# A change to a kernel

A Trainium2 kernel in raw Bass. Each change is traced through the code before it is run; then its result is given, and at the end why.

## The inputs

From the reference program:

~~~python
D_MODEL = 1024
BATCH = 1
SEQ = 256
DEPTH = 1
D_MIX = D_MODEL
N_MIXERS = 4
GROUP_W = D_MIX // N_MIXERS
HEAD_DIM = 64
N_HEADS_GROUP = GROUP_W // HEAD_DIM
QK_SCALE = HEAD_DIM ** -0.5
POOL_WINDOWS = (2, 4, 8, 16)
POOL_CH = GROUP_W // len(POOL_WINDOWS)
MAX_WINDOW = 16
RWKV_DECAY_LORA = 64
RWKV_A_LORA = 64
RWKV_GATE_LORA = 128
RWKV_COLS = 3 * GROUP_W + RWKV_DECAY_LORA + RWKV_A_LORA + RWKV_GATE_LORA
RWKV_GN_EPS = 64e-5
GLA_GATE_LORA = 16
GLA_GATE_TAU = 16.0
GLA_COLS = 4 * GROUP_W + GLA_GATE_LORA
CHUNK = 64
D_IN = GROUP_W + 4 * GROUP_W + RWKV_COLS + GLA_COLS
D_FF = 2816
NORM_EPS = 1e-6
GATE_FLOOR = 1e-30
DEPTH_2 = 2
N_A = DEPTH_2 // 2
N_B = DEPTH_2 - N_A
LRU_WIDTH = D_MODEL
LRU_BLOCKS = 4
LRU_BW = LRU_WIDTH // LRU_BLOCKS
CONV_W = 4
LRU_C = 8.0
N_HEADS = 16
D_ATTN = N_HEADS * HEAD_DIM
Q_BLOCK = 128
EPS = 1e-6
_drawn_inputs = setup_inputs
def setup_inputs(seed=0):
    out = dict(first_inputs(seed))
    for name, value in second_inputs(seed + 1).items():
        if name != "x":
            out[name + "_2"] = value
    return out
def setup_inputs(seed=0):
    import zlib
    import numpy as np
    out = dict(_drawn_inputs(seed))
    spreads = {}
    factors = {'pool_b': 8.0,
     'rwkv_k_k': 4.322,
     'rwkv_ln_b': 8.0,
     'ffn1_norm_2': 8.0,
     'mix_norm_2': 4.854,
     'a_b_r_2': 8.0,
     'a_b_i_2': 8.0,
     'kv_norm_2': 14.572,
     'k_norm_2': 25.503,
     'q_norm_2': 24.534,
     'ffn2_norm_2': 8.0,
     'a_conv_b_2': 2.989}
    for name, (base, spread) in spreads.items():
        noise = np.random.default_rng([zlib.crc32(name.encode()), seed]).standard_normal(out[name].shape)
        drawn = base * np.exp(spread * noise) if base else spread * noise
        out[name] = __import__('jax').numpy.asarray(drawn.astype(out[name].dtype))
    for name, factor in factors.items():
        out[name] = (out[name] * factor).astype(out[name].dtype)
    return out
~~~

## The kernel

This version passes the check below. Parts that the changes do not touch are left out, as marked.

~~~python
import concourse.bass as bass
from concourse import mybir
from contextlib import ExitStack
import math
F32 = mybir.dt.float32
F32R = mybir.dt.float32r
U32 = mybir.dt.uint32
ALU = mybir.AluOpType
ACT = mybir.ActivationFunctionType
P = 128
SEQ = 256
D = 1024
KD = D // P
TB = SEQ // P
G = 256
FF = 2816
NFC = FF // P
HD = 64
QK_SCALE = HD ** -0.5
NORM_EPS = 1e-6
# ... lines 21 to 23 left out
CHUNK = 64
NCH = SEQ // CHUNK
LRU_C = 8.0
MASKED_OUT = -1e30
RING = 6
VERSIONS = 10
BLK = 1024
# ... lines 31 to 36 left out
HALF = D // 2
NEAR = HALF // P
PAIR = 2 * P
# ... lines 40 to 45 left out
GROUPS = [(0, 1, 2, 3), (4, 5, 6, 7), (8, 9, 10, 11), (12, 13, 14, 15), (16, 17, 18, 19), (20, 21)]
# ... lines 47 to 61 left out
RAW_ROWS = {"lru_out": 4, "attn_out": 2}
def plan_blocks():
    first, stored, kinds, at = {}, {}, [], 0
    def add(phase, names, in_hbm=None):
        nonlocal at
        first[phase], stored[phase] = len(kinds), at
        kinds.extend(names)
        at += in_hbm or len(names)
# ... lines 70 to 73 left out
    add("ffn_c", ffn_kinds(), 3 * NFC)
    add("lru_in", ["split_in"] * 8)
# ... lines 76 to 84 stand in the diff
FIRST, STORED, KINDS, NBLK = plan_blocks()
DVE_SPLITS = (0, 1, 2, 3, 5)
BEHIND_ROWS = {"ffn_b": "mix_out", "ffn_d": "lru_out", "ffn_f": "attn_out"}
# ... lines 88 to 92 left out
Y_BEFORE = {"mix_out": 0, "lru_out": Y_SPLIT[0], "attn_out": Y_SPLIT[0] + Y_SPLIT[1]}
# ... lines 94 to 107 left out
    at, out = 0, {}
# ... lines 109 to 112 left out
CONST_AT, NCONST = const_offsets()
FIRST_CONSTS = sum(CONST_AT["all_ones"])
def tile_bank(i, spare):
    if i < 4:
        return 4 + i
# ... lines 118 to 124 stand in the diff
    return i
def lru_branch_block(i):
    return FIRST["lru_mid"] + LRU_ORDER.index(4 + i)
MIX_IN_ORDER = (25, 26, 21, 22, 19, 20, 23, 24) + tuple(range(9)) + (17, 18) + tuple(range(9, 17))
MIX_BANKS = (6, 7, 0, 1, 6, 7, 0, 1) + (6, 7) * 10
def mix_taken_before(p):
    earlier = [i for i in range(p) if MIX_BANKS[i] == MIX_BANKS[p]]
# ... lines 132 to 137 stand in the diff
    return n % RING
def nth(n):
    return n // RING + 1
def is_split(n):
    return KINDS[n] not in ("in", "lru", "rows")
def columns_of(n):
    return HALF if KINDS[n] in ("near", "far_short") else BLK
SPLITS_SO_FAR = [sum(is_split(m) for m in range(n % RING, n + 1, RING)) for n in range(NRING)]
def nth_split(n):
    return SPLITS_SO_FAR[n]
# ... lines 148 to 155 left out
class Chain:
    def __init__(self, engine, sem):
        self.engine, self.sem, self.count = engine, sem, 0
    def __call__(self, ins):
        ins.then_inc(self.sem, 1)
        self.count += 1
        self.engine.wait_ge(self.sem, self.count)
def build(nc, x_in, blocks, consts, out):
    ctx = ExitStack()
    with ctx:
        def sb(name, shape, dt=F32):
            return ctx.enter_context(nc.sbuf_tensor(name, shape, dt))
        def sem(name):
            return ctx.enter_context(nc.semaphore(name))
        raw = sb("raw", [P, RING, BLK])
        splits_at = nc.sbuf_base
        w_hi = sb("w_hi", [P, RING, BLK], F32R)
        w_lo = sb("w_lo", [P, RING, BLK], F32R)
        x = sb("x", [P, KD, SEQ])
        xn_at = nc.sbuf_base
        xn = sb("xn", [P, KD, 2, SEQ], F32R)
# ... lines 177 to 179 left out
        kv_in = nc.alloc_sbuf_tensor_at("kv_in", [P, KD, 2, SEQ], F32R, offset=kv_at)
# ... lines 181 to 184 left out
        cst = sb("cst", [P, NCONST])
        rstd = sb("rstd", [P, SEQ])
        rms = sb("rms", [P, SEQ])
        rstd_col = sb("rstd_col", [P, TB])
# ... lines 189 to 193 left out
        ps = ctx.enter_context(nc.psum_tensor("ps", [P, 8, 512], F32))
        HID = NFC * 2 * SEQ
        gate_up = arena[:, HID:HID + 2 * SEQ].rearrange("p (a b) -> p a b", a=2)
        gs = arena[:, HID + 2 * SEQ:HID + 3 * SEQ]
        squares_sum = arena[:, HID + 3 * SEQ:HID + 5 * SEQ]
# ... lines 199 to 203 left out
        def const(name, i=None, width=1):
            at, w = CONST_AT[name]
            if i is None:
                return cst[:, at:at + w]
            return cst[:, at + i * width:at + (i + 1) * width]
        arrived = [sem(f"arrived{s}") for s in range(RING)]
        hi_ready = [sem(f"hi_ready{s}") for s in range(RING)]
        lo_ready = [sem(f"lo_ready{s}") for s in range(RING)]
        used = [sem(f"used{s}") for s in range(RING)]
# ... lines 213 to 222 left out
        sum_ready = sem("sum_ready")
        total_ready = sem("total_ready")
        rms_ready = sem("rms_ready")
        first_rstd_ready = sem("first_rstd_ready")
        scaled_ready = sem("scaled_ready")
        rstd_ready = sem("rstd_ready")
        xn_hi_ready = sem("xn_hi_ready")
        xn_lo_ready = sem("xn_lo_ready")
# ... lines 231 to 237 left out
        dve_chain = sem("dve_chain")
# ... lines 239 to 251 left out
        def carve(at, *shape, of=None):
            size = 1
            for d in shape:
                size *= d
            piece = (arena if of is None else of)[:, at:at + size]
            if len(shape) == 2:
                return piece.rearrange("p (a b) -> p a b", a=shape[0])
            if len(shape) == 3:
                return piece.rearrange("p (a b c) -> p a b c", a=shape[0], b=shape[1])
            return piece
        def over(ap, n):
            return ap.unsqueeze(1).broadcast_to([ap.shape[0], n, ap.shape[1]])
        def flat(ap):
            return ap.rearrange("p a b -> p (a b)")
        def pair(b, n=8):
            return ps[:, b:b + 2, :].rearrange("p b (m s) -> p (b m) s", m=n // 2)
        def bank(b, n=2):
            return ps[:, b, :].rearrange("p (m s) -> p m s", m=n)
# ... lines 270 to 307 left out
        l_t, inv, inv_t, lak_t = (carve(2048 + 512 * i, 8, CHUNK, of=in_xn) for i in range(4))
# ... lines 309 to 311 left out
        state = [None] + [carve(4104 + 128 * i, 2, HD, of=in_splits) for i in range(3)]
# ... lines 313 to 315 left out
        ev = {name: sem(name) for name in (
            "proj_out gla_z gla_abs gla_ln gla_min gla_decay vt_done vt_out gla_qk sc_done sc_out o_done o_sq "
            "on_done on_root y_ready y_made y_hi y_lo lb_exp fn_done pool_ready pool_done folds "
            "qk_made qk_done qk_out far_out "
            "rw_mixed rw_lora_in rw_lora rw_iclr rw_rate rw_scan rw_cum rw_inv rw_g rw_kk_sq rw_kk_n rw_kk_max rw_kk_rn "
            "rw_dec rw_v rw_bonus_in rw_bonus rw_bonus_out rw_tok rw_tok_out rw_mat rw_mat_out rw_y rw_ym rw_z rw_z_out "
            "rw_lv rw_lv_out rw_wt rw_wt_out rw_ut rw_ut_out rw_u rw_u_out rw_st rw_st_out rw_o rw_o_out rw_mean rw_dev "
            "rw_var rw_gn_root").split()}
        def need(engine, name, value):
            engine.wait_ge(ev[name], value)
# ... lines 326 to 330 left out
        lru_a = carve(8216, KD, SEQ)
        lru_i = carve(10264, KD, SEQ)
# ... lines 333 to 341 stand in the diff
        stick = [carve(4096 + 768 * i, 6, P) for i in range(2)]
        pass_on = [carve(5632 + 774 * i, 6, P + 1) for i in range(2)]
        left = carve(7180, 6, P + 1)
        row_end = carve(11026, 6, P + 1)
        weights = [carve(7954 + 768 * i, 6, P) for i in range(2)]
# ... lines 347 to 356 stand in the diff
            sp.dma_start(cst[:, 0:FIRST_CONSTS], consts[:, 0:FIRST_CONSTS]).then_inc(gains_loaded, 16)
            sp.dma_start(raw[:, 0, :], blocks[0, :, :]).then_inc(arrived[0], 16)
            for a in range(4):
                sp.dma_start(x[:, 2 * a:2 * a + 2, :], x_in[:, 2 * a:2 * a + 2, :]).then_inc(x_loaded[a], 16)
            sp.dma_start(raw[:, 1, 0:HALF], blocks[1, :, 0:HALF]).then_inc(half_loaded, 16)
            sp.dma_start(raw[:, 1, HALF:], blocks[1, :, HALF:]).then_inc(arrived[1], 16)
            for n in range(2, RING):
                sp.dma_start(raw[:, n, :], blocks[n, :, :]).then_inc(arrived[n], 16)
            sp.dma_start(cst[:, FIRST_CONSTS:], consts[:, FIRST_CONSTS:]).then_inc(const_loaded, 16)
            def load(n, phase):
                before = n - RING
                if is_split(before):
                    sp.wait_ge(lo_ready[slot(n)], nth_split(before))
                else:
                    sp.wait_ge(used[slot(n)], nth(before))
                at, h0 = n - FIRST[phase], STORED[phase]
# ... lines 373 to 378 left out
                if KINDS[n] == "near":
                    c = NFC - 1 if at == NEAR_LAST else (at - 2 * LEAD) // 3 if at < near_block(FFN_STEPS) else at - near_block(FFN_STEPS) + FFN_STEPS
                    sp.dma_start(raw[:, slot(n), 0:HALF], blocks[h0 + stored_down(c), :, 0:HALF])\
                        .then_inc(arrived[slot(n)], 16)
                elif KINDS[n].startswith("far"):
                    i = 0 if at < NEAR_LAST else at - NEAR_LAST
                    group = GROUPS[i % len(GROUPS)]
                    start, stop = h0 + stored_down(group[0]), h0 + stored_down(group[-1]) + 1
                    cols = slice(HALF + PAIR * (i // len(GROUPS)), HALF + PAIR * (i // len(GROUPS) + 1))
# ... lines 388 to 393 stand in the diff
            for phase in ORDER:
                for n in range(max(FIRST[phase], RING), LAST[phase]):
                    load(n, phase)
            for a in range(4):
                sp.wait_ge(x_ready, 4 * (VERSIONS - 1) + a + 1)
                sp.dma_start(out[:, 2 * a:2 * a + 2, :], x[:, 2 * a:2 * a + 2, :]).then_inc(stored, 16)
            sp.wait_ge(stored, 16 * 4)
        @block.gpsimd
        def _(pool):
            def lo(n):
                pool.wait_ge(hi_ready[slot(n)], nth_split(n))
# ... lines 405 to 408 left out
                ins.then_inc(lo_ready[slot(n)], 1)
            def low_pieces(n, first):
# ... lines 411 to 414 left out
                ins.then_inc(lo_ready[slot(n)], 1)
            chain = Chain(pool, pool_chain)
            def mixer_tables():
                pool.wait_ge(const_loaded, 16)
                pool.wait_ge(rstd_ready, 2)
# ... lines 420 to 480 left out
        def _(act):
            chain = Chain(act, act_chain)
            state = {"next": 0, "norms": 0, "taken": 0}
            end = NRING
            def hi(n):
# ... lines 486 to 488 left out
                cols = slice(0, columns_of(n))
                nc.scalar.activation(w_hi[:, slot(n), cols], raw[:, slot(n), cols], ACT.Copy)\
                    .then_inc(hi_ready[slot(n)], 1)
            def hi_until(n):
                while state["next"] <= min(n, end - 1):
                    if is_split(state["next"]):
                        hi(state["next"])
                    state["next"] += 1
            def preload(func):
                chain(nc.scalar.activation(table[:, 0:4], table[:, 4:8], func))
            def norm(version, gains, then=ACT.Silu, after=None, behind=None):
                for a in range(4):
# ... lines 501 to 514 left out
                    nc.scalar.activation(squares(a, gains), pair_of_x(a), ACT.Square).then_inc(sq_ready, 1)
                    if version == 0:
                        hi_until(a + 1)
                preload(ACT.Sqrt)
# ... lines 519 to 524 stand in the diff
                if gains == "both":
                    act.wait_ge(scaled_ready, 1)
                    nc.scalar.activation(rms[:, :], scaled, ACT.Sqrt, scale=1.0 / D, bias=eps_squared[:, :]).then_inc(rms_ready, 1)
# ... lines 528 to 530 left out
                else:
                    nc.scalar.activation(rms[:, :], ps[:, 3, 0:SEQ], ACT.Sqrt, scale=1.0 / D, bias=const("norm_eps"))\
                        .then_inc(rms_ready, 1)
                if then:
                    preload(then)
            def norm_behind_rows(version, phase, gains):
                n0 = FIRST[phase]
                def square(a):
                    nc.scalar.activation(squares(a, gains), pair_of_x(a), ACT.Square).then_inc(sq_ready, 1)
# ... lines 540 to 549 left out
                act.wait_ge(total_ready, state["norms"])
                nc.scalar.activation(rms[:, :], ps[:, 3, 0:SEQ], ACT.Sqrt, scale=1.0 / D, bias=const("norm_eps"))\
                    .then_inc(rms_ready, 1)
# ... lines 553 to 675 left out
            def lru():
# ... lines 677 to 705 left out
                def gelu(half):
                    need(act, "lru_z", half + 1)
                    fours = slice(4 * half, 4 * half + 4)
                    nc.scalar.activation(gelu_z[:, fours, :], gelu_z[:, fours, :], ACT.Sigmoid,
                                         scale=2 * math.sqrt(2 / math.pi)).then_inc(ev["lru_gelu"], 1)
# ... lines 711 to 742 left out
                for i in range(RAW_ROWS["lru_out"], KD):
                    if i == KD - 1:
                        hi_until(FIRST["ffn_d"])
                    y_high("lru_out", lru_gate, i, "y_ready")
                hi_until(FIRST["ffn_d"] + 4)
# ... lines 748 to 792 stand in the diff
                    need(act, "at_z", c + 1)
                    z = ps[:, 2 * (c % 2):2 * (c % 2) + 2, 0:3 * P].rearrange("p b (m s) -> p b m s", m=3)
                    if c >= 2:
                        need(act, "at_w", c - 1)
                    for out_ap, scale in ((stick[c % 2][:, :, :], QK_SCALE), (pass_on[c % 2][:, :, 0:P], -QK_SCALE)):
                        ins = nc.scalar.activation(out_ap.rearrange("p (b m) s -> p b m s", b=2), z, ACT.Sigmoid, scale=scale)
                    ins.then_inc(ev["at_sig"], 1)
# ... lines 800 to 820 stand in the diff
                    y_high("attn_out", y, i, "at_y")
                hi_until(out_rows + 5)
                output(KD - 1)
# ... lines 824 to 831 left out
            steps = [
# ... lines 833 to 849 left out
        def _(v):
            chain = Chain(v, dve_chain)
            x_tiles, xn_tiles, sums_done, norms, roots = [0], [0], [0], [0], [0]
            def lo(n):
                v.wait_ge(hi_ready[slot(n)], nth_split(n))
                cols = slice(0, columns_of(n))
# ... lines 856 to 859 left out
            def low_halves(gains, a):
                for k in (2 * a, 2 * a + 1):
                    xn_tiles[0] += 1
                    v.wait_ge(xn_hi_ready, xn_tiles[0])
                    halves = halves_of(gains)
# ... lines 865 to 885 left out
                def add(a):
                    if a < 3:
                        v.wait_ge(acc_done, 3 * sums_done[0] + a + 1)
                    else:
                        v.wait_ge(used[slot(LAST[rows] - 1)], nth(LAST[rows] - 1))
                    nc.vector.scalar_tensor_tensor(pair_of_x(a), ps[:, a, :], scale, pair_of_x(a), ALU.mult, ALU.add)\
                        .then_inc(x_ready, 1)
                    x_tiles[0] += 1
                    v.wait_ge(x_ready, x_tiles[0])
# ... lines 895 to 932 left out
                def reciprocal(out_ap):
                    roots[0] += 1
                    v.wait_ge(rms_ready, roots[0])
                    return nc.vector.reciprocal(out_ap, rms[:, :])
# ... lines 937 to 974 left out
            def end_ffn(n0, scale, gains):
# ... lines 976 to 978 left out
                def add(a):
                    last = n0 + (near_block(NFC - 1), near_block(NFC - 1), far_block(5), far_block(11))[a]
                    b = (0, 2, 4, 0)[a]
                    v.wait_ge(used[slot(last)], nth(last))
                    of_x = x[:, 2 * a:2 * a + 2, :]
                    chain(nc.vector.scalar_tensor_tensor(of_x, ps[:, b:b + 2, 0:SEQ], scale, of_x, ALU.mult, ALU.add))
                    nc.vector.scalar_tensor_tensor(of_x, ps[:, b:b + 2, SEQ:], scale, of_x, ALU.mult, ALU.add)\
                        .then_inc(x_ready, 1)
                    x_tiles[0] += 1
                    v.wait_ge(x_ready, x_tiles[0])
# ... lines 989 to 1001 left out
                far_lo(10)
                add(2)
# ... lines 1004 to 1011 stand in the diff
                    chain(nc.vector.reciprocal(first_rstd, first_rstd))
                    return
# ... lines 1014 to 1019 left out
            def signal(ins, name):
                ins.then_inc(ev[name], 1)
                sent[name] = sent.get(name, 0) + 1
                v.wait_ge(ev[name], sent[name])
            sent = {}
            tt = nc.vector.tensor_tensor
            stt = nc.vector.scalar_tensor_tensor
            tsc = nc.vector.tensor_scalar
            def take(n, b, dst, scale=None):
                v.wait_ge(used[slot(n)], nth(n))
                src = ps[0:dst.shape[0], b, 0:SEQ]
                by = rstd[0:dst.shape[0], :]
                if scale is None:
                    ins = tt(dst, src, by, ALU.mult)
                else:
                    ins = stt(dst, src, scale, by, ALU.mult, ALU.mult)
                signal(ins, "proj_out")
# ... lines 1037 to 1316 left out
            def lru():
# ... lines 1318 to 1336 left out
                halves = [slice(0, 4), slice(4, 8)]
# ... lines 1338 to 1387 left out
                    if i > 4:
                        y_low("lru_out", lru_gate, i - 1)
# ... lines 1390 to 1419 stand in the diff
                    chain(nc.vector.memset(buf[:, :, P:], 0.0))
                    for j in range(2):
# ... lines 1422 to 1426 left out
                nc.vector.tensor_copy(mask_ident, const("ident"))
                for m in range(2):
# ... lines 1429 to 1467 stand in the diff
                    y_low("attn_out", y, i)
                lo(FIRST["attn_out"] + 5)
# ... lines 1470 to 1484 left out
            steps = [
# ... lines 1486 to 1500 left out
        def _(pe):
# ... lines 1502 to 1513 left out
            def feature_tiles(tiles, after_norm=None, between=None, in_halves=False):
                for k in range(KD):
                    if after_norm is not None:
                        pe.wait_ge(xn_lo_ready, KD * SPLIT_NORMS.index(after_norm) + k + 1)
                    for n, b in tiles:
# ... lines 1519 to 1522 left out
                        wh, wl = (w[:, slot(n), k * P:k * P + P] for w in (w_hi, w_lo))
# ... lines 1524 to 1563 left out
                        ins = nc.tensor.matmul(ps[:, 3, at:at + SEQ], const("all_ones"), of[:, half * SEQ:half * SEQ + SEQ],
                                               start=half == 0 and at == 0, stop=half == halves - 1 and of is parts[-1][0])
# ... lines 1566 to 1687 left out
                        ins = nc.tensor.transpose(bank(b)[:, t, c * P:c * P + P], src[:, c, t * P:t * P + P], const("ident"))
# ... lines 1689 to 1713 left out
            def projections(n0, norm, total, spare):
                before = taken[0]
                taken[0] += total
                together = 2 if norm == "g_lru" else 4
                todo = iter(range(together, total))
                def products(tiles, **when):
                    if norm in DIRECT_GAINS:
                        direct_tiles(tiles, **when)
                    else:
                        head_tiles(tiles, kv_in if norm == "g_kv" else xn, **when)
                products([(n0 + i, ps[:, 4 + i, 0:SEQ]) for i in range(together)], after_norm=norm,
                         between=(3, total_squares) if together == 4 else (KD - 2, lambda: total_squares(2)))
                def tile(count=1):
                    for _ in range(count):
                        i = next(todo)
                        if tile_before(i, spare):
                            need(pe, "proj_out", before + tile_before(i, spare))
                        if tile_bank(i, spare) == 3:
                            pe.wait_ge(rstd_ready, norms[0])
                        products([(n0 + i, ps[:, tile_bank(i, spare), 0:SEQ])])
                return tile
# ... lines 1735 to 1742 left out
            def mixer_one():
                n0 = FIRST["mix_in"]
                order = iter(range(2, 27))
                def tile(count=1):
                    for _ in range(count):
                        p = next(order)
                        if mix_taken_before(p):
                            need(pe, "proj_out", mix_taken_before(p))
                        direct_tiles([(n0 + p, ps[:, MIX_BANKS[p], 0:SEQ])])
# ... lines 1752 to 1930 left out
                for closes, lhs, rhs in ((False, u, mrb_t), (True, v_tok, mrk_t)):
                    for t in range(TB):
                        for c in range(2):
                            for e in range(2):
                                for j in range(2):
                                    own, cols = slice(CHUNK * e, CHUNK * e + CHUNK), slice(c * P + HD * j, c * P + HD * j + HD)
# ... lines 1937 to 1956 left out
            def lru():
                before = taken[0]
                projections(FIRST["lru_in"], "g_lru", KD, LRU_SPARE)(KD - 2)
                def gates(b):
                    n = lru_gates_block(b)
                    need(pe, "lru_xc", 2 * b + 2)
                    pe.wait_ge(arrived[slot(n)], 16 * nth(n))
                    for half in range(2):
                        i = 2 * b + half
                        need(pe, *(("proj_out", before + i + 1) if i < 4 else ("lru_ri", i - 3)))
                        for gate in range(2):
                            where = bank(4 + i % 4)[:, gate, :]
# ... lines 1969 to 1971 left out
                        ins.then_inc(used[slot(n)] if half else ev["lru_gates_done"], 1)
# ... lines 1973 to 1984 left out
                need(pe, "proj_out", before + KD + 4)
                for i in range(RAW_ROWS["lru_out"]):
                    need(pe, "y_ready", i + 1)
# ... lines 1988 to 2046 stand in the diff
                    for j, rows in halves:
                        mm(ps[:, b + j, 0:2 * P], q_t[rows, c, P:], k_t[rows, c, :], start=True, stop=False)
                    for j, rows in halves:
                        mm(ps[:, b + j, 2 * P:3 * P], q_t[rows, c, 0:P], k_t[rows, c, 0:P], start=False, stop=False)
                    if c == 0:
                        need(pe, "at_mask", 1)
                    for j in range(2):
                        ins = mm(ps[:, b + j, P:3 * P], mask_ident, mask_twice, start=False, stop=True)
                    ins.then_inc(ev["at_z"], 1)
# ... lines 2056 to 2062 stand in the diff
                    heads = [(slice(HD * j, HD * j + HD), slice(c * P + HD * j, c * P + HD * j + HD), 3 * j) for j in range(2)]
                    for rows, cols, m in heads:
                        mm(o[rows, P:], v_heads[:, 0, cols], w[:, m, :], start=True, stop=False)
                    for rows, cols, m in heads:
                        mm(o[rows, P:], v_heads[:, 1, cols], w[:, m + 1, :], start=False, stop=True)
                    for rows, cols, m in heads:
                        ins = mm(o[rows, 0:P], v_heads[:, 0, cols], w[:, m + 2, :], start=True, stop=True)
                    ins.then_inc(ev["at_o"], 1)
                def rows(i, outputs=range(KD)):
# ... lines 2072 to 2098 stand in the diff
                    for j in range(2):
# ... lines 2100 to 2113 stand in the diff
                weighted_values(KD - 1)
                rows(1, range(4, KD))
                for i in range(RAW_ROWS["attn_out"], KD):
                    output_rows("attn_out", i)
            steps = [
# ... lines 2119 to 2134 left out
def lay_out(inp):
    import numpy as np
    def features(w, cols=None):
# ... lines 2138 to 2150 left out
    mix_in = np.concatenate([ga, gl[:, :4 * G], hg[:, G:2 * G], hg[:, :G], hg[:, 2 * G:], pool, rw], 1)
# ... lines 2152 to 2159 left out
    blocks = np.concatenate([
# ... lines 2161 to 2166 left out
    cst = np.zeros((P, NCONST), np.float32)
    def put(name, a):
        at, w = CONST_AT[name]
# ... lines 2170 to 2210 left out
    inv = np.float32(1) / np.minimum(np.arange(SEQ)[None, :] + 1, windows[:, None]).astype(np.float32)
# ... lines 2212 to 2231 left out
~~~

## The check

Each version is built for the chip and then run in the instruction-level simulator with its race detector on. The run must end, and the outputs must be finite and agree with the reference within bounds. A version can fail by a data race, a semaphore race, a deadlock, NaN or inf, wrong values, a read of memory that it has not written, or a refusal by the build. The simulator fills memory that was never written with NaN and refuses most reads of bytes that still belong to an earlier tile.

## Change 1, to the kernel above

~~~diff
--- before.py
+++ after.py
@@ -76,9 +76,9 @@
     add("lru_mid", ["split_in" if at >= 4 else "lru" for at in LRU_ORDER])
     add("lru_out", ["rows"] * RAW_ROWS["lru_out"] + ["split_out"] * (8 - RAW_ROWS["lru_out"]))
     add("ffn_d", ffn_kinds(), 3 * NFC)
-    add("kv", ["split_in"] * 8 + ["split_rows"] * 8)
+    add("kv", ["split_cols"] * 8 + ["split_rows"] * 8)
     add("ffn_e", ffn_kinds(), 3 * NFC)
-    add("q_in", ["split_in"] * 8)
+    add("q_in", ["split_cols"] * 8)
     add("attn_out", ["rows"] * RAW_ROWS["attn_out"] + ["split_out"] * (8 - RAW_ROWS["attn_out"]))
     add("ffn_f", ffn_kinds(), 3 * NFC)
     return first, stored, kinds, at
@@ -118,7 +118,7 @@
     return i - 4 if i < 4 + spare else 4 + (i - 4 - spare) % 4
 def tile_before(i, spare):
     return 0 if i < 4 + spare else i - 3 - (spare if i < 8 + spare else 0)
-LRU_SPARE, HEADS_SPARE = 4, 2
+LRU_SPARE = 4
 def lru_gates_block(b):
     return FIRST["lru_mid"] + LRU_ORDER.index(b)
 def branch_bank(i):
@@ -132,6 +132,7 @@
     return earlier[-1] + 1 if earlier else 0
 MIX_OUT_ORDER = ((4, 6), (5, 7), (0, 0), (1, 1), (6, 4), (7, 5), (2, 2), (3, 3))
 DIRECT_GAINS = ("g_mix",)
+TOKEN_NORMS = ("g_kv", "g_attn")
 TWO_SUMS = ("both", "g_lru")
 SPLIT_NORMS = ("g_ffn_a", "g_ffn_b", "both", "g_lru", "g_ffn_d", "g_kv", "g_ffn_e", "g_attn", "g_ffn_f")
 def slot(n):
@@ -333,9 +334,10 @@
         lru_h = carve(12312, KD, SEQ)
         lru_t = carve(14360, KD, SEQ)
         sp = sb("sp", [P, 4, KD])
-        raw_heads = carve(0, KD, SEQ)
-        q_inv = sb("q_inv", [P, 4, TB, 2, 2])
-        sq_heads = [carve(at, 2, SEQ) for at in (9490, 10258, 11800, 12312)]
+        heads_tok = carve(0, TB, D)
+        heads_inv = sb("heads_inv", [P, 2, TB, 8])
+        heads_eps = sb("heads_eps", [P, TB])
+        sq_heads = [carve(at, 2 * SEQ) for at in (9490, 10258, 11800, 12312)]
         q_t = carve(2048, KD, SEQ)
         k_t = carve(13004, KD, SEQ)
         v_heads = carve(15052, TB, D)
@@ -347,10 +349,14 @@
         weights_t = [carve(9490 + 768 * i, 6, P) for i in range(2)]
         mask_ident, mask_twice = kv_in[:, 0, 0, 0:P], kv_in[:, 1, 0, 0:2 * P]
         for name in ("lru_abs lru_ln lru_xc lru_sq lru_z lru_gelu lru_gates_done lru_ri lru_sp lru_a lru_m lru_root "
-                     "heads_sq heads_n heads_root heads_ready q_sums q_root q_inv v_out at_z at_mask at_sig at_w at_wt "
-                     "at_wt_out at_o at_y col_done col_out").split():
+                     "heads_sq heads_sums heads_root heads_unit heads_turned heads_ready v_out at_z at_mask at_sig at_w at_wt "
+                     "at_wt_out at_o at_y").split():
             ev[name] = sem(name)
-        TAKEN_BEFORE = {"mix_in": 0, "lru_in": 27, "kv": 27 + 2 * KD, "q_in": 27 + 3 * KD}
+        TAKEN_BEFORE = {"mix_in": 0, "lru_in": 27}
+        def token_bank(half, t):
+            return 4 + 2 * half + t
+        def token_tiles(b):
+            return ps[:, b, :].rearrange("p (o m) -> p o m", m=P)
         block = ctx.enter_context(nc.Block())
         @block.sync
         def _(sp):
@@ -388,6 +394,10 @@
                     sp.dma_start(raw[:, slot(n), 0:PAIR * len(group)].rearrange("p (o m) -> p o m", m=PAIR),
                                  blocks[start:stop:(3 if len(group) == 4 else 1), :, cols].rearrange("o p m -> p o m"))\
                         .then_inc(arrived[slot(n)], 16)
+                elif KINDS[n] == "split_cols":
+                    start, cols = h0 + 4 * (at // 4), slice(PAIR * (at % 4), PAIR * (at % 4) + PAIR)
+                    sp.dma_start(raw[:, slot(n), :].rearrange("p (o m) -> p o m", m=PAIR),
+                                 blocks[start:start + 4, :, cols].rearrange("o p m -> p o m")).then_inc(arrived[slot(n)], 16)
                 else:
                     sp.dma_start(raw[:, slot(n), :], blocks[h0 + at, :, :]).then_inc(arrived[slot(n)], 16)
             sp.wait_ge(half_lo, 1)
@@ -519,6 +529,8 @@
                 if behind:
                     hi_until(behind)
                 state["norms"] += 1
+                if gains in TOKEN_NORMS:
+                    return
                 if gains in FFN_OF:
                     take_low(FFN_OF[gains], FIRST["ffn_" + "abcdef"[FFN_OF[gains]]], 0)
                 act.wait_ge(total_ready, state["norms"])
@@ -748,45 +760,57 @@
             def y_high(phase, tiles, i, made):
                 need(act, made, i + 1)
                 nc.scalar.activation(xn[:, i, 0, :], tiles[:, i, :], ACT.Copy).then_inc(ev["y_hi"], 1)
-            def heads_square(k, a):
-                need(act, "proj_out", TAKEN_BEFORE["kv" if k == 1 else "q_in"] + 2 * a + 2)
-                nc.scalar.activation(sq_heads[a][:, :, :], raw_heads[:, 2 * a:2 * a + 2, :], ACT.Square)\
-                    .then_inc(ev["heads_sq"], 1)
-            def heads_root(k, a):
-                need(act, "heads_n", 4 * (k - 1) + a + 1)
-                nc.scalar.activation(sq_heads[a][:, :, :], bank(4 + a if k == 1 else 2 + a % 2), ACT.Sqrt, scale=1.0 / HD,
-                                     bias=const("norm_eps")).then_inc(ev["heads_root"], 1)
+            def heads_square(u, n0):
+                last = n0 + 4 * (u % 2) + 3
+                act.wait_ge(used[slot(last)], nth(last))
+                for t in range(TB):
+                    nc.scalar.activation(sq_heads[2 * (u % 2) + t], ps[:, token_bank(u % 2, t), :], ACT.Square)\
+                        .then_inc(ev["heads_sq"], 1)
+            def heads_root(u):
+                for t in range(TB):
+                    need(act, "heads_sums", 2 * u + t + 1)
+                    ins = nc.scalar.activation(heads_inv[:, u % 2, t, :], heads_inv[:, u % 2, t, :], ACT.Sqrt, scale=1.0 / HD,
+                                               bias=heads_eps[:, t:t + 1])
+                ins.then_inc(ev["heads_root"], 1)
+            def heads_take(u, t, dst, by):
+                need(act, "heads_turned", 2 * u + t + 1)
+                half = u % 2
+                nc.scalar.activation(dst[:, 4 * half:4 * half + 4, t * P:t * P + P], token_tiles(token_bank(half, t)), ACT.Copy,
+                                     scale=const(by)).then_inc(ev["heads_ready"], 1)
             def shared_kv():
                 n0 = FIRST["kv"]
                 for a in range(4):
                     hi_until(n0 + 5 + a)
                     high_halves("g_ffn_e", a)
-                for a in range(4):
-                    heads_square(1, a)
-                    hi_until(n0 + 9 + a)
-                for a in range(4):
-                    heads_root(1, a)
-                    hi_until(n0 + 13 + a)
+                act.wait_ge(total_ready, state["norms"])
+                nc.scalar.activation(rstd_col[:, :], ps[:, 3, SEQ:SEQ + TB], ACT.Sqrt, scale=1.0 / D, bias=const("norm_eps"))
+                nc.scalar.activation(rms[:, :], ps[:, 3, 0:SEQ], ACT.Sqrt, scale=1.0 / D, bias=const("norm_eps"))\
+                    .then_inc(rms_ready, 1)
+                heads_square(0, n0)
+                hi_until(n0 + 9)
+                heads_root(0)
+                hi_until(n0 + 12)
+                for t in range(TB):
+                    heads_take(0, t, k_t, "k_norm")
+                hi_until(n0 + 13)
+                heads_square(1, n0)
+                hi_until(n0 + 14)
+                heads_root(1)
+                hi_until(n0 + 16)
+                for t in range(TB):
+                    heads_take(1, t, k_t, "k_norm")
                 hi_until(n0 + 2 * KD + 4)
                 act.wait_ge(used[slot(n0 + 2 * KD - 1)], nth(n0 + 2 * KD - 1))
-                need(act, "col_out", 1)
+                act.wait_ge(rstd_ready, state["norms"])
                 for t in range(TB):
                     ins = nc.scalar.activation(v_heads[:, t, :], ps[:, 2 * t:2 * t + 2, :].rearrange("p b s -> p (b s)"),
                                                ACT.Copy, scale=rstd_col[:, t:t + 1])
                 ins.then_inc(ev["v_out"], 1)
             def attention():
-                out_rows = FIRST["attn_out"]
-                hi_until(FIRST["q_in"] + KD - 1)
-                def token_roots(first, last):
-                    need(act, "q_sums", last + 1)
-                    nc.scalar.activation(q_inv[:, first:last + 1, :, :, :].rearrange("p a t i j -> p (a t i j)"),
-                                         ps[:, 7 if first == 3 else 2, 8 * first:8 * last + 8],
-                                         ACT.Sqrt, scale=1.0 / HD, bias=const("norm_eps")).then_inc(ev["q_root"], 1)
-                heads_square(2, 0)
-                heads_square(2, 1)
-                token_roots(0, 1)
-                heads_square(2, 2)
-                token_roots(2, 2)
+                n0, out_rows = FIRST["q_in"], FIRST["attn_out"]
+                hi_until(n0 + KD - 1)
+                heads_square(2, n0)
+                heads_root(2)
                 preload(ACT.Sigmoid)
                 need(act, "at_mask", 1)
                 def sigmoids(c):
@@ -800,21 +824,27 @@
                 def output(c):
                     need(act, "at_o", c + 1)
                     nc.scalar.activation(y[:, c, :], bank(6 + c % 2)[:, 0, :], ACT.Copy).then_inc(ev["at_y"], 1)
-                sigmoids(0)
-                sigmoids(1)
-                heads_square(2, 3)
-                token_roots(3, 3)
-                preload(ACT.Sigmoid)
-                for c in range(KD):
-                    if c + 2 < KD:
-                        sigmoids(c + 2)
+                def take_weights(c):
                     need(act, "at_wt", c + 1)
                     nc.scalar.activation(weights_t[c % 2][:, :, :].rearrange("p (b m) s -> p b (m s)", b=2),
                                          ps[:, 4:6, 0:3 * P], ACT.Copy).then_inc(ev["at_wt_out"], 1)
+                heads_take(2, 0, q_t, "q_norm")
+                sigmoids(0)
+                sigmoids(1)
+                preload(ACT.Sqrt)
+                heads_square(3, n0)
+                heads_root(3)
+                preload(ACT.Sigmoid)
+                take_weights(0)
+                sigmoids(2)
+                heads_take(3, 0, q_t, "q_norm")
+                for c in range(1, KD):
+                    if c + 2 < KD:
+                        sigmoids(c + 2)
+                    take_weights(c)
                     if c == KD - 1:
                         hi_until(out_rows + 4)
-                    if c:
-                        output(c - 1)
+                    output(c - 1)
                     if c == KD - 2:
                         hi_until(out_rows + 3)
                 for i in (2, 3):
@@ -1004,8 +1034,12 @@
                 prepare(2)
                 add(3)
                 prepare(3)
-                if gains:
+                if gains and gains not in TOKEN_NORMS:
                     inverse_root(gains)
+            def token_norm(gains):
+                norms[0] += 1
+                v.wait_ge(total_ready, norms[0])
+                return nc.vector.tensor_scalar(heads_eps[:, :], ps[:, 3, SEQ:SEQ + TB], NORM_EPS / D, NORM_EPS * NORM_EPS, ALU.mult, ALU.add)
             def gain_x(a):
                 if a < 0:
                     v.wait_ge(first_rstd_ready, 1)
@@ -1390,30 +1424,41 @@
                 lo(FIRST["lru_out"] + 6)
                 y_low("lru_out", lru_gate, 7)
                 lo(FIRST["lru_out"] + 7)
-            def heads_take(n0, a):
-                for i in (2 * a, 2 * a + 1):
-                    take(n0 + i, tile_bank(i, HEADS_SPARE), raw_heads[:, i, :])
-            def heads_finish(k, a, dst, by):
-                need(v, "heads_root", 4 * (k - 1) + a + 1)
-                both = slice(2 * a, 2 * a + 2)
-                chain(nc.vector.reciprocal(sq_heads[a][:, :, :], sq_heads[a][:, :, :]))
-                signal(stt(dst[:, both, :], raw_heads[:, both, :], const(by), sq_heads[a][:, :, :], ALU.mult, ALU.mult),
-                       "heads_ready")
+            def heads_sums(u):
+                for t in range(TB):
+                    need(v, "heads_sq", 2 * u + t + 1)
+                    signal(nc.vector.tensor_reduce(heads_inv[:, u % 2, t, :], sq_heads[2 * (u % 2) + t].rearrange("p (g s) -> p g s", s=HD),
+                                                   axis=mybir.AxisListType.X, op=ALU.add), "heads_sums")
+            def heads_unit(u):
+                half = u % 2
+                need(v, "heads_root", u + 1)
+                inv = heads_inv[:, half, :, :].rearrange("p t g -> p (t g)")
+                chain(nc.vector.reciprocal(inv, inv))
+                for t in range(TB):
+                    by = heads_inv[:, half, t, :].unsqueeze(2).broadcast_to([P, 8, HD])
+                    signal(tt(heads_tok[:, t, HALF * half:HALF * half + HALF].rearrange("p (g s) -> p g s", s=HD),
+                              ps[:, token_bank(half, t), :].rearrange("p (g s) -> p g s", s=HD), by, ALU.mult), "heads_unit")
+            def heads_take(u, t, dst, by):
+                need(v, "heads_turned", 2 * u + t + 1)
+                half = u % 2
+                tsc(dst[:, 4 * half:4 * half + 4, t * P:t * P + P], token_tiles(token_bank(half, t)), const(by), None, ALU.mult)\
+                    .then_inc(ev["heads_ready"], 1)
             def shared_kv():
                 n0 = FIRST["kv"]
                 lo(n0 + 5)
-                heads_take(n0, 0)
-                heads_take(n0, 1)
                 for a in range(4):
                     low_halves("g_ffn_e", a)
+                roots[0] += 1
+                v.wait_ge(rms_ready, roots[0])
+                chain(token_norm("g_kv"))
+                nc.vector.reciprocal(rstd_col[:, :], rstd_col[:, :]).then_inc(rstd_ready, 1)
+                heads_sums(0)
+                heads_unit(0)
+                chain(nc.vector.reciprocal(rstd[:, :], rms[:, :]))
                 lo(n0 + 9)
-                need(v, "col_done", 1)
-                signal(nc.vector.tensor_copy(rstd_col[:, :], ps[:, 3, 0:TB]), "col_out")
-                heads_take(n0, 2)
-                heads_take(n0, 3)
+                heads_sums(1)
+                heads_unit(1)
                 lo(n0 + 13)
-                for a in range(4):
-                    heads_finish(1, a, k_t, "k_norm")
             def attention():
                 n0 = FIRST["q_in"]
                 for buf in pass_on:
@@ -1429,39 +1474,22 @@
                     ins = nc.vector.tensor_copy(mask_twice[:, m * P:m * P + P], const("not_before"))
                 signal(ins, "at_mask")
                 lo(n0 + 5)
-                def take_query(i):
-                    take(n0 + i, tile_bank(i, HEADS_SPARE), raw_heads[:, i, :])
-                def invert(nth_root, first, last):
-                    need(v, "q_root", nth_root)
-                    roots = q_inv[:, first:last + 1, :, :, :].rearrange("p a t i j -> p (a t i j)")
-                    signal(nc.vector.reciprocal(roots, roots), "q_inv")
-                def scaled_queries(a):
-                    need(v, "heads_n", 4 + a + 1)
-                    both = slice(2 * a, 2 * a + 2)
-                    signal(stt(q_t[:, both, :], raw_heads[:, both, :], const("q_norm"), bank(6 + a % 2), ALU.mult, ALU.mult),
-                           "heads_ready")
-                for i in range(5):
-                    take_query(i)
-                invert(1, 0, 1)
-                take_query(5)
-                scaled_queries(0)
-                scaled_queries(1)
-                take_query(6)
-                invert(2, 2, 2)
+                token_norm("g_attn").then_inc(rstd_ready, 1)
+                v.wait_ge(rstd_ready, norms[0])
+                heads_sums(2)
+                heads_unit(2)
+                heads_take(2, 1, q_t, "q_norm")
                 for c in range(KD):
-                    if c == 1:
-                        take_query(7)
-                        scaled_queries(2)
+                    if c == 2:
+                        heads_sums(3)
+                        heads_unit(3)
+                        heads_take(3, 1, q_t, "q_norm")
                     need(v, "at_sig", c + 1)
                     chain(nc.vector.tensor_tensor_scan(flat(left)[:, ::-1], flat(pass_on[c % 2])[:, ::-1],
                                                        flat(row_end)[:, ::-1], 1.0, ALU.mult, ALU.add))
                     if c >= 2:
                         need(v, "at_wt", c - 1)
                     signal(tt(weights[c % 2][:, :, :], stick[c % 2][:, :, :], left[:, :, 1:], ALU.mult), "at_w")
-                    if c == 1:
-                        invert(3, 3, 3)
-                    if c == 2:
-                        scaled_queries(3)
                 for i in (2, 3, 4):
                     lo(FIRST["attn_out"] + i)
                 for i in (2, 3):
@@ -1988,59 +2016,58 @@
                     add_direct(FIRST["lru_out"] + i, lru_gate[:, i, :], start=i == 0)
                 for i in range(RAW_ROWS["lru_out"], KD):
                     output_rows("lru_out", i)
-            def heads_squares(k, a):
-                need(pe, "heads_sq", 4 * (k - 1) + a + 1)
-                if a >= 2 and k == 2:
-                    need(pe, "heads_root", 4 + a - 1)
-                mm(ps[:, 4 + a if k == 1 else 2 + a % 2, :], const("head_ones"), flat(sq_heads[a]), start=True, stop=True)\
-                    .then_inc(ev["heads_n"], 1)
+            def token_totals(over_features=False):
+                norms[0] += 1
+                pe.wait_ge(sum_ready, norms[0])
+                if over_features:
+                    mm(ps[:, 3, 0:SEQ], const("all_ones"), squares_sum[:, 0:SEQ], start=True, stop=True)
+                for t in range(TB):
+                    ins = mm(ps[:, 3, SEQ + t:SEQ + t + 1], squares_sum[:, t * P:t * P + P], const("all_ones")[:, 0:1], start=True, stop=True)
+                ins.then_inc(total_ready, 1)
+            def token_steps(n0, halves, half, steps, after_norm=None):
+                for k in steps:
+                    n = n0 + 4 * half + k // 2
+                    if after_norm is not None:
+                        pe.wait_ge(xn_lo_ready, KD * SPLIT_NORMS.index(after_norm) + k + 1)
+                    if k % 2 == 0:
+                        pe.wait_ge(lo_ready[slot(n)], nth_split(n))
+                    wh, wl = (w[:, slot(n), :].rearrange("p (o k m) -> p k o m", k=2, m=P)[:, k % 2] for w in (w_hi, w_lo))
+                    for t in range(TB):
+                        where, tok = token_tiles(token_bank(half, t)), slice(t * P, t * P + P)
+                        mm(where, halves[:, k, 0, tok], wh, start=k == 0, stop=False)
+                        mm(where, halves[:, k, 0, tok], wl, start=False, stop=False)
+                        ins = mm(where, halves[:, k, 1, tok], wh, start=False, stop=k == KD - 1)
+                    if k % 2:
+                        ins.then_inc(used[slot(n)], 1)
+            def turn(u, t):
+                need(pe, "heads_unit", 2 * u + t + 1)
+                half = u % 2
+                for i in range(4):
+                    at = HALF * half + i * P
+                    ins = nc.tensor.transpose(ps[:, token_bank(half, t), i * P:i * P + P], heads_tok[:, t, at:at + P], const("ident"))
+                ins.then_inc(ev["heads_turned"], 1)
             def shared_kv():
                 n0 = FIRST["kv"]
-                before = taken[0]
-                tile = projections(n0, "g_kv", KD, HEADS_SPARE)
-                tile(2)
+                token_steps(n0, kv_in, 0, range(7), "g_kv")
+                token_totals(over_features=True)
+                token_steps(n0, kv_in, 0, (7,), "g_kv")
+                token_steps(n0, kv_in, 1, range(6))
+                turn(0, 0)
+                turn(0, 1)
+                token_steps(n0, kv_in, 1, (6, 7))
                 pe.wait_ge(rstd_ready, norms[0])
-                for t in range(TB):
-                    ins = mm(ps[:, 3, t:t + 1], rstd[0:1, t * P:t * P + P], const("all_ones")[0:1, 0:1], start=True, stop=True)
-                ins.then_inc(ev["col_done"], 1)
-                tile(2)
-                need(pe, "col_out", 1)
-                need(pe, "proj_out", before + 6)
                 for k in range(KD):
                     rows_tile(n0 + KD + k, kv_in[:, k, :, :], start=k == 0, stop=k == KD - 1)
-                    if 1 <= k < 5:
-                        need(pe, "proj_out", before + KD)
-                        heads_squares(1, k - 1)
+                    if k == 2:
+                        turn(1, 0)
+                        turn(1, 1)
+                need(pe, "heads_ready", 4)
             def attention():
                 n0 = FIRST["q_in"]
-                before = taken[0]
-                tile = projections(n0, "g_attn", KD, HEADS_SPARE)
-                def token_squares(a):
-                    need(pe, "heads_sq", 4 + a + 1)
-                    if a == 3:
-                        need(pe, "heads_ready", 4 + 2)
-                    for t in range(TB):
-                        for i in range(2):
-                            at = 8 * a + 4 * t + 2 * i
-                            ins = mm(ps[:, 7 if a == 3 else 2, at:at + 2], sq_heads[a][:, i, t * P:t * P + P], const("head_ones")[:, 0:P:HD],
-                                     start=True, stop=True)
-                    ins.then_inc(ev["q_sums"], 1)
-                def over_features(a):
-                    need(pe, "q_inv", max(a, 1))
-                    if a >= 2:
-                        need(pe, "heads_ready", 4 + a - 1)
-                    for i in range(2):
-                        for t in range(TB):
-                            for j in range(2):
-                                ins = mm(ps[HD * j:HD * j + HD, 6 + a % 2, i * SEQ + t * P:i * SEQ + t * P + P],
-                                         q_inv[:, a, t, i, j:j + 1].broadcast_to([P, HD]), const("ident"), start=True, stop=True)
-                    ins.then_inc(ev["heads_n"], 1)
                 def logits(c):
-                    need(pe, "heads_ready", 4 + c // 2 + 1)
-                    if c == 0:
-                        need(pe, "proj_out", before + 6)
+                    need(pe, "heads_ready", 6 if c < 4 else 8)
                     if c == 1:
-                        need(pe, "q_root", 2)
+                        pe.wait_ge(rstd_ready, norms[0])
                     if c >= 2:
                         need(pe, "at_sig", c - 1)
                     b, halves = 2 * (c % 2), [(j, slice(HD * j, HD * j + HD)) for j in range(2)]
@@ -2056,7 +2083,7 @@
                 def weighted_values(c):
                     need(pe, "at_wt_out", c + 1)
                     if c < 2:
-                        need(pe, "heads_ready", 4 + 3 + c)
+                        need(pe, "heads_ready", 8)
                     else:
                         need(pe, "at_y", c - 1)
                     o, w = bank(6 + c % 2)[:, 0, :], weights_t[c % 2]
@@ -2072,27 +2099,7 @@
                     need(pe, "at_sig", KD)
                     need(pe, "at_y", i + 1)
                     add_direct(FIRST["attn_out"] + i, y[:, i, :], start=i == 0, stop=i == KD - 1, outputs=outputs)
-                def unused_products(count):
-                    for _ in range(count):
-                        mm(ps[:, 4, 0:SEQ], const("ident"), cst[:, CONST_AT["level"][0]:CONST_AT["level"][0] + SEQ], start=True, stop=True)
-                tile()
-                token_squares(0)
-                token_squares(1)
-                tile()
-                over_features(0)
-                over_features(1)
-                tile()
-                token_squares(2)
-                logits(0)
-                logits(1)
-                tile()
-                over_features(2)
-                need(pe, "proj_out", before + KD)
-                logits(2)
-                token_squares(3)
-                logits(3)
-                unused_products(2)
-                for c in range(KD):
+                def turn_weights(c):
                     need(pe, "at_w", c + 1)
                     if c:
                         need(pe, "at_wt_out", c)
@@ -2100,14 +2107,31 @@
                         for m in range(3):
                             ins = nc.tensor.transpose(ps[:, 4 + j, m * P:m * P + P], weights[c % 2][:, 3 * j + m, :], const("ident"))
                     ins.then_inc(ev["at_wt"], 1)
-                    if c == 1:
-                        over_features(3)
+                token_steps(n0, xn, 0, range(7), "g_attn")
+                token_totals()
+                token_steps(n0, xn, 0, (7,), "g_attn")
+                token_steps(n0, xn, 1, range(3))
+                turn(2, 0)
+                turn(2, 1)
+                token_steps(n0, xn, 1, (3,))
+                logits(0)
+                token_steps(n0, xn, 1, (4,))
+                logits(1)
+                token_steps(n0, xn, 1, (5, 6, 7))
+                logits(2)
+                turn_weights(0)
+                logits(3)
+                turn(3, 0)
+                turn(3, 1)
+                for c in range(1, KD):
+                    turn_weights(c)
                     if c == KD - 1:
                         rows(0, range(4, KD))
-                    if c:
-                        weighted_values(c - 1)
+                    weighted_values(c - 1)
                     if c == KD - 2:
                         rows(0, range(4))
+                    if c == 1:
+                        logits(4)
                     if c + 4 < KD:
                         logits(c + 4)
                 rows(1, range(4))
~~~

### Trace

1. Hunks in order.
- Kinds of `kv` and `q_in` become `split_cols`, with the same counts.
- `HEADS_SPARE` goes and `TOKEN_NORMS` comes.
- `heads_tok`, `heads_inv`, `heads_eps` and flat `sq_heads` replace `raw_heads` and `q_inv`. Semaphore names change, and `token_bank` maps to banks 4 to 7.
- SP gains a load form for `split_cols`.
- ACT's `norm` returns early for the two token norms. ACT also squares, roots and takes per unit `u` (0, 1 for K; 2, 3 for Q).
- DVE skips `inverse_root` and gains `token_norm`, `heads_sums`, `heads_unit` and `heads_take`.
- PE gains `token_totals`, `token_steps` and `turn`, and `attention` is reordered.

2. Block layout. The old stationary operand was `w[:, slot(n), k*P:k*P+P]`, so stored block o holds column k*128+m. The load takes `blocks[start:start+4, :, cols]` with `cols` 256 wide at `PAIR*(at%4)`. For at=5 that is tiles 4 to 7 and k=2,3. PE reads `n0 + 4*half + k//2`, which for half=1, k=2 is at=5, and selects `[:, k % 2]` of "(o k m)", a [128,4,128] operand. It matches. `is_split` and `columns_of` treat the new name as a full split block, and 8 blocks still take 8 stored places.

3. Head norm arithmetic. With t the token's square sum, raw·rstd over sqrt(mean(raw²)·rstd²+eps) equals raw/sqrt(mean(raw²)+eps·(t/D+eps)). `heads_eps` is t·eps/D + eps². ACT's Sqrt uses `scale=1/HD` and this bias. The values agree.

4. Do `squares_sum[:, 0:SEQ]` hold the whole sum? The tensor has two halves, and `TWO_SUMS` names only "both" and "g_lru". Old `projections` passed 2 for g_lru and called `total_squares` bare for K and Q. The folding lines are left out, but this fits a single half here.

5. Counts of norms. PE adds one in `token_totals`, ACT one before its return, DVE one in `token_norm`. For g_kv ACT increments `rms_ready` once and DVE adds one to `roots`; for g_attn neither does. `rstd_ready` rises once for each. DVE's other uses of `norms` are left out.

6. Arena overlap. `sq_heads` covers 9490–10002, 10258–10770, 11800–12312 and 12312–12824; `squares_sum` starts at 12032. Units 1 and 3 write the last two only after `act.wait_ge(used[slot(last)], nth(last))`, an increment of a later matmul than `token_totals`; TensorE matmuls complete in program order, as the Trainium skill's TensorE page states. `weights_t` starts at 9490 over `sq_heads[0]`. Its first write needs `at_wt` 1, which needs `at_w` 1, issued after DVE's signalled `heads_sums(2)`. It closes. `k_t` starts at 13004, clear of the ranges named here.

7. K phase, liveness. PE runs half 0, k=0..6, totals, k=7. ACT's hi of n0+6, n0+7, n0+8 needs ring predecessors n0, n0+1, n0+2, released at k=1, 3, 5. Then ACT waits totals, squares unit 0 and roots after `heads_sums` 1 and 2. DVE reaches these after `low_halves` and `rms_ready`, with no wait on later PE work.
PE meanwhile does half 1, k=0..5, then `turn(0,0)` on `heads_unit` 1. ACT's `hi_until(n0+12)` needs n0+6 used, at k=5, ahead of the turn. `hi_until(n0+14)` needs n0+8 used, that is rows k=0, ahead of `turn(1,0)` at k=2. PE's k=1 needs n0+9 low, which DVE makes before `heads_sums(1)`. `hi_until(n0+16)` needs n0+10, rows k=2, again before the turn. n0+13 low follows `heads_unit(1)`, and PE wants it at k=5. No cycle.

8. Bank 3 in K. ACT reads it twice, the second read carrying `rms_ready`; DVE waits for that, then reads columns 256–257, then chains, then increments `rstd_ready`. PE's rows write banks 0 to 3 only after `pe.wait_ge(rstd_ready, norms[0])`. The Trainium skill's PSUM page makes even two readers of one bank a collision, and this order avoids it. The first ACT write, `rstd_col`, is on the same strict-FIFO ACT queue ahead of the signalled one.

9. Banks 4 to 7. `turn(u,t)` overwrites its bank after DVE's last read (`heads_unit` 2u+t+1). ACT's square of that bank came earlier through `heads_sq`, `heads_sums`, `heads_root`. ffn_e may reuse them only after `need(pe, "heads_ready", 4)`, the four ACT takes. Transposes into bank 4 beside open groups in 6 and 7 clear no bits there, since a zero region is one bank. At the phase start, k=0 writes banks 4 and 5 behind the same earlier PE waits as the old four-tile start, which wrote banks 4 to 7.

10. Q phase. PE: half 0, totals, k=7, half 1 k=0..2, turns 5 and 6, half 1 k=3, then `logits(0)` on `heads_ready` 6. ACT gives one (t=0), DVE one (t=1). Could ACT's unit-3 take stand in for DVE's? It needs `turn(3,0)`, issued after `logits(3)`, itself past the wait. So 6 means exactly both, and 8 likewise.
`logits(1)` overwrites bank 3 after `rstd_ready`, carried by `token_norm`. After k=7 and `logits(2)`, `turn_weights(0)` writes banks 4 and 5, whose takes are covered by 6.

11. Unit 3. ACT squares it after `sigmoids(1)`. DVE runs `heads_sums(3)` at c=2 after `at_w` 2, without needing `at_sig` 3 first. ACT roots, DVE scales, and PE's `turn(3,0)` follows `logits(3)`, whose `at_sig` 2 is met. DVE's take wants `heads_turned` 8, which PE supplies without waiting on `at_w` 3. ACT's `sigmoids(2)` wants `at_z` 3 and `at_w` 1, both met.
At c=1, PE needs `at_w` 2 and `at_wt_out` 1, then `heads_ready` 8 before bank 6 is rewritten. `logits(4)` needs `at_sig` 3; `logits(5)` needs `at_sig` 4, given by ACT's c=1 `sigmoids(3)` from `at_z` 4. A middle trip, c=3: `logits(7)` needs `at_sig` 6, ACT's c=3 `sigmoids(5)` from `at_z` 6, already issued at c=2. At c=7 `rows(0, range(4, KD))` finds all sigmoids done. No cycle.

12. `heads_eps` and `heads_inv` reuse. DVE rewrites `heads_eps` for Q after having waited `heads_root` 2, so ACT's K reads are finished. `token_norm`'s result is waited on before `heads_sums(2)`, whose signal lets ACT read it. Column 0 of `heads_inv` is rewritten on DVE after its last waited use.

13. Is `rstd` read too early now? `rstd_ready` rises before `chain(nc.vector.reciprocal(rstd[:, :], rms[:, :]))`. A printed reader, `take`, is on DVE itself. The ffn_e lines that scale by `rstd` are left out; a reader on DVE is safe by the chain.

14. Operands. Each DVE read has one PSUM input; per-partition scales are [P,1]; Copy with a pointer scale already serves `v_heads`. GpSimd gets no PSUM. SBUF grows by two floats per partition and semaphore names fall by three.

15. Weighing. No fault followed from the printed lines. The riskiest new access is the rewrite of banks 4 to 7 after the split ACT/DVE takes, closed by `need(pe, "heads_ready", 6 if c < 4 else 8)` and `need(pe, "heads_ready", 8)`. What remains is unseen: DVE's `norms` use and the ffn_e readers of `rstd`. The forecast is a pass.

Verdict before the run: it passes the check (chance of passing: 80 in 100).

### Result

The version passed the check. It also gave the right result on a Trainium2 chip.

## Why change 1 passed

A near version failed with a data race:

~~~text
PsumBankConflict: PSUM bank conflict (core 0): DVE READ(ps) and the earlier Activation READ(ps) both use PSUM bank 3, partitions 0-31, and nothing orders them: the earlier instruction is Activation instruction #724 and engine DVE is only synchronized with Activation instructions through #723.
Prior Instruction I-4252 : ACT Activation wait:S[total_ready]>=7 out=[dt.float32@rstd_col_set:[[2, 128], [1, 2]]] in=[dt.float32@ps_set+1536:[[4096, 128], [1, 2]], dt.float32@cst_set+88:[[4934, 128], [1, 1]], 0.0009765625, 0] func=ActivationFunctionType.Sqrt  update:S[rms_ready]++1
[cut]
~~~

From that version to this one (the hunks that bear on the fault; 3 others are left out):

~~~diff
--- before.py
+++ after.py
@@ -784,5 +784,6 @@
                     high_halves("g_ffn_e", a)
                 act.wait_ge(total_ready, state["norms"])
-                nc.scalar.activation(rstd_col[:, :], ps[:, 3, 0:TB], ACT.Sqrt, scale=1.0 / D, bias=const("norm_eps"))\
+                nc.scalar.activation(rstd_col[:, :], ps[:, 3, SEQ:SEQ + TB], ACT.Sqrt, scale=1.0 / D, bias=const("norm_eps"))
+                nc.scalar.activation(rms[:, :], ps[:, 3, 0:SEQ], ACT.Sqrt, scale=1.0 / D, bias=const("norm_eps"))\
                     .then_inc(rms_ready, 1)
                 heads_square(0, n0)
@@ -1448,10 +1449,11 @@
                 for a in range(4):
                     low_halves("g_ffn_e", a)
+                roots[0] += 1
+                v.wait_ge(rms_ready, roots[0])
                 chain(token_norm("g_kv"))
+                nc.vector.reciprocal(rstd_col[:, :], rstd_col[:, :]).then_inc(rstd_ready, 1)
                 heads_sums(0)
                 heads_unit(0)
-                roots[0] += 1
-                v.wait_ge(rms_ready, roots[0])
-                nc.vector.reciprocal(rstd_col[:, :], rstd_col[:, :]).then_inc(rstd_ready, 1)
+                chain(nc.vector.reciprocal(rstd[:, :], rms[:, :]))
                 lo(n0 + 9)
                 heads_sums(1)
~~~

The place most likely to break is the pair of bank 3 reads in K's `shared_kv`. ACT reads `ps[:, 3, SEQ:SEQ + TB]` into `rstd_col`, then `ps[:, 3, 0:SEQ]` into `rms`. DVE's `token_norm` reads the first of these columns again. Both engines wait on `total_ready`, which orders each after PE but neither after the other.

The rule is printed in the message and on the Trainium skill's PSUM page: two engines reading one bank and quadrant collide, and the columns do not matter.

The near version called `chain(token_norm("g_kv"))` first and only later ran `v.wait_ge(rms_ready, roots[0])`. Its message names that pair: "DVE READ(ps) and the earlier Activation READ(ps)", on bank 3, with the prior instruction I-4252, which reads `ps_set+1536` (3 × 512) and increments `rms_ready`. DVE was synchronized only through #723.

Here `v.wait_ge(rms_ready, roots[0])` stands before `token_norm`. The increment sits on ACT's second read, so on ACT's strict FIFO queue both reads precede it. PE's `rows_tile` reaches bank 3 only after `pe.wait_ge(rstd_ready, norms[0])`, raised after the chained `token_norm`.

In Q, ACT's `norm` returns before any bank 3 read. Its next one follows `logits(1)`, which waits `rstd_ready`.

The trace in hindsight. The forecast was right. Step 8 decided it: it took the two ACT reads, DVE's wait on `rms_ready` and the PSUM page's rule on two readers, which is the pair the near version's message names. Step 15 ranked the rewrite of banks 4 to 7 as riskier, but the near version's fault was in bank 3.

Step 11 is loose: "from `at_z` 6, already issued at c=2". `logits(5)` gives `at_z` 6 and is issued in trip c=1, by `logits(c + 4)`; c=2 issues `logits(6)`. The conclusion stands. The other counts recompute.

Steps 4, 5 and 13 rested partly on left-out lines (the folding, DVE's other uses of `norms`, the readers of `rstd`). The simulator pass closes those doubts for the check; the separate chip run gave the right result.

To carry over. When a change makes a second engine read a PSUM bank that another engine already reads after the same semaphore, check that something orders the later reader behind the earlier engine's last read of that bank, such as a wait, ahead of the later read in program order, on an increment attached to that last read.
